# Start-up order of a fused encoder step: query projection moved ahead of the memory key/value projection, with matching slab order and prefetch

A Trainium2 kernel in Tile, reviewed for correctness before it was run.

## The reference

~~~python
import jax, jax.numpy as jnp
from jax import lax
import numpy as np
D_MODEL = 1024
BATCH = 1
SEQ = 1024
DEPTH = 1
DEC_BATCH = 1
DEC_SEQ = 32
PAST_LEN = 1024
CHUNK = 64
BR_WIDTH = D_MODEL // 4
N_BRANCH = 5
A_BLOCK = 128
A_GROUPS = 4
A_HEAD = BR_WIDTH // A_GROUPS
B_KERNEL = 31
C_KERNEL = 3
D_WINDOWS = (2, 4, 8, 16)
D_GROUPS = 4
D_GROUP_DIM = BR_WIDTH // D_GROUPS
D_HIST = max(D_WINDOWS) - 1
N_MEM = 256
X_HEADS = 4
X_HEAD_DIM = BR_WIDTH // X_HEADS
D_FF = ((8 * D_MODEL // 3 + 255) // 256) * 256
W_IN_COLS = 9 * BR_WIDTH
EPS = 1e-6
kernel_name = "hybrid_streaming_encoder_step"
def rmsnorm(x, g):
    x32 = x.astype(jnp.float32)
    y = x32 * lax.rsqrt(jnp.mean(x32 * x32, axis=-1, keepdims=True) + EPS) * g.astype(jnp.float32)
    return y.astype(x.dtype)
def layernorm(x, g, b):
    x32 = x.astype(jnp.float32)
    mu = jnp.mean(x32, axis=-1, keepdims=True)
    var = jnp.mean(jnp.square(x32 - mu), axis=-1, keepdims=True)
    y = (x32 - mu) * lax.rsqrt(var + EPS) * g.astype(jnp.float32) + b.astype(jnp.float32)
    return y.astype(x.dtype)
def causal_dwconv(x_ext, w):
    c = x_ext.shape[-1]
    return lax.conv_general_dilated(x_ext, w[:, None, :].astype(x_ext.dtype), (1,), 'VALID',
                                    dimension_numbers=('NWC', 'WIO', 'NWC'), feature_group_count=c)
def gmlp_spatial(v, ws, bs):
    bsz, L, _ = v.shape
    pad = (-L) % A_BLOCK
    vb = jnp.pad(v, ((0, 0), (0, pad), (0, 0))).reshape(bsz, -1, A_BLOCK, A_GROUPS, A_HEAD)
    idx = jnp.arange(A_BLOCK)
    mask = (idx[None, :] // CHUNK) <= (idx[:, None] // CHUNK)
    wm = jnp.where(mask[None], ws, jnp.zeros_like(ws))
    s = jnp.einsum('gij,bnjgc->bnigc', wm, vb) + bs.T[None, None, :, :, None]
    return s.reshape(bsz, -1, A_GROUPS * A_HEAD)[:, :L]
def multiscale_pool(d_ext, pos0, d_w, d_scale):
    bsz, Lx, _ = d_ext.shape
    L = Lx - D_HIST
    cs = jnp.cumsum(d_ext.astype(jnp.float32), axis=1)
    cs0 = jnp.concatenate([jnp.zeros((bsz, 1, BR_WIDTH), jnp.float32), cs], axis=1)
    pos = pos0 + jnp.arange(L)
    outs = []
    for g, w in enumerate(D_WINDOWS):
        sl = slice(g * D_GROUP_DIM, (g + 1) * D_GROUP_DIM)
        csg = cs0[:, :, sl]
        win_sum = csg[:, D_HIST + 1:D_HIST + 1 + L] - csg[:, D_HIST + 1 - w:D_HIST + 1 - w + L]
        cnt = jnp.minimum(w, pos + 1).astype(jnp.float32)[None, :, None]
        outs.append(win_sum / cnt - d_ext[:, D_HIST:, sl].astype(jnp.float32))
    pooled = jnp.stack(outs, axis=2).astype(d_ext.dtype)
    mixed = jnp.einsum('blgc,gcd->blgd', pooled, d_w).reshape(bsz, L, BR_WIDTH)
    return mixed * d_scale
def memory_attention(zq, mem_k, mem_v):
    bsz, L, _ = zq.shape
    q = zq.reshape(bsz, L, X_HEADS, X_HEAD_DIM)
    s = jnp.einsum('blhd,bmhd->bhlm', q, mem_k).astype(jnp.float32) * (X_HEAD_DIM ** -0.5)
    p = jax.nn.softmax(s, axis=-1)
    o = jnp.einsum('bhlm,bmhd->blhd', p, mem_v.astype(jnp.float32))
    return o.reshape(bsz, L, BR_WIDTH).astype(zq.dtype)
def memory_kv(mem, mem_norm_g, w_mem_kv):
    bsz = mem.shape[0]
    kv = rmsnorm(mem, mem_norm_g) @ w_mem_kv
    k = kv[..., :BR_WIDTH].reshape(bsz, N_MEM, X_HEADS, X_HEAD_DIM)
    v = kv[..., BR_WIDTH:].reshape(bsz, N_MEM, X_HEADS, X_HEAD_DIM)
    return k, v
def trunk_layer(x, pos0, hist_b, hist_c, hist_d, mem_k, mem_v, lp):
    (norm1_g, w_in, a_ln_g, a_ln_b, a_ws, a_bs, b_conv_w, b_conv_b, b_ln_g, b_ln_b,
     c_conv_w, d_w, d_scale, w_branch, w_gate, b_gate, w_out, norm2_g,
     w_ffn_gate, w_ffn_up, w_ffn_down) = lp
    W = BR_WIDTH
    xn = rmsnorm(x, norm1_g)
    z = xn @ w_in
    za, zb, zc, zd, zq = z[..., :2 * W], z[..., 2 * W:4 * W], z[..., 4 * W:7 * W], z[..., 7 * W:8 * W], z[..., 8 * W:]
    ga = jax.nn.gelu(za)
    ua = ga[..., :W]
    va = layernorm(ga[..., W:], a_ln_g, a_ln_b)
    oa = ua * gmlp_spatial(va, a_ws, a_bs)
    b_in = zb[..., :W] * jax.nn.sigmoid(zb[..., W:])
    b_ext = jnp.concatenate([hist_b, b_in], axis=1)
    ob = jax.nn.silu(layernorm(causal_dwconv(b_ext, b_conv_w) + b_conv_b, b_ln_g, b_ln_b))
    c_b, c_c, c_x = zc[..., :W], zc[..., W:2 * W], zc[..., 2 * W:]
    c_ext = jnp.concatenate([hist_c, c_c * c_x], axis=1)
    oc = c_b * causal_dwconv(c_ext, c_conv_w)
    d_ext = jnp.concatenate([hist_d, zd], axis=1)
    od = multiscale_pool(d_ext, pos0, d_w, d_scale)
    oe = memory_attention(zq, mem_k, mem_v)
    branches = (oa, ob, oc, od, oe)
    merged = jax.nn.sigmoid(xn @ w_gate[0] + b_gate[0]) * (branches[0] @ w_branch[0])
    for n in range(1, N_BRANCH):
        merged = merged + jax.nn.sigmoid(xn @ w_gate[n] + b_gate[n]) * (branches[n] @ w_branch[n])
    x = x + merged @ w_out
    hn = rmsnorm(x, norm2_g)
    x = x + (jax.nn.silu(hn @ w_ffn_gate) * (hn @ w_ffn_up)) @ w_ffn_down
    return x, va, b_ext[:, -(B_KERNEL - 1):], c_ext[:, -(C_KERNEL - 1):], d_ext[:, -D_HIST:]
def setup_inputs(seed: int = 0) -> dict:
    key = jax.random.key(seed)
    ks = iter(jax.random.split(key, 40))
    f32 = jnp.float32
    def nrm(shape, scale):
        return jax.random.normal(next(ks), shape, f32) * scale
    W = BR_WIDTH
    return {
        "x_prompt": nrm((BATCH, SEQ, D_MODEL), 1.0),
        "x_sample": nrm((DEC_BATCH, DEC_SEQ, D_MODEL), 1.0),
        "mem_prompt": nrm((BATCH, N_MEM, D_MODEL), 1.0),
        "cache_mem_k": nrm((DEPTH, DEC_BATCH, N_MEM, X_HEADS, X_HEAD_DIM), 1.0),
        "cache_mem_v": nrm((DEPTH, DEC_BATCH, N_MEM, X_HEADS, X_HEAD_DIM), 1.0),
        "state_conv_b": nrm((DEPTH, DEC_BATCH, B_KERNEL - 1, W), 0.5),
        "state_conv_c": nrm((DEPTH, DEC_BATCH, C_KERNEL - 1, W), 0.5),
        "state_pool_d": nrm((DEPTH, DEC_BATCH, D_HIST, W), 1.0),
        "norm1_g": 1.0 + nrm((DEPTH, D_MODEL), 0.05),
        "mem_norm_g": 1.0 + nrm((DEPTH, D_MODEL), 0.05),
        "w_in": nrm((DEPTH, D_MODEL, W_IN_COLS), D_MODEL ** -0.5),
        "a_ln_g": 1.0 + nrm((DEPTH, W), 0.05),
        "a_ln_b": nrm((DEPTH, W), 0.02),
        "a_ws": nrm((DEPTH, A_GROUPS, A_BLOCK, A_BLOCK), A_BLOCK ** -0.5),
        "a_bs": 1.0 + nrm((DEPTH, A_GROUPS, A_BLOCK), 0.1),
        "b_conv_w": nrm((DEPTH, B_KERNEL, W), B_KERNEL ** -0.5),
        "b_conv_b": nrm((DEPTH, W), 0.02),
        "b_ln_g": 1.0 + nrm((DEPTH, W), 0.05),
        "b_ln_b": nrm((DEPTH, W), 0.02),
        "c_conv_w": nrm((DEPTH, C_KERNEL, W), C_KERNEL ** -0.5),
        "d_w": nrm((DEPTH, D_GROUPS, D_GROUP_DIM, D_GROUP_DIM), D_GROUP_DIM ** -0.5),
        "d_scale": 1.0 + nrm((DEPTH, W), 0.1),
        "w_mem_kv": nrm((DEPTH, D_MODEL, 2 * W), D_MODEL ** -0.5),
        "w_branch": nrm((DEPTH, N_BRANCH, W, D_MODEL), W ** -0.5),
        "w_gate": nrm((DEPTH, N_BRANCH, D_MODEL, D_MODEL), D_MODEL ** -0.5),
        "b_gate": nrm((DEPTH, N_BRANCH, D_MODEL), 0.02),
        "w_out": nrm((DEPTH, D_MODEL, D_MODEL), 0.5 * D_MODEL ** -0.5),
        "norm2_g": 1.0 + nrm((DEPTH, D_MODEL), 0.05),
        "w_ffn_gate": nrm((DEPTH, D_MODEL, D_FF), D_MODEL ** -0.5),
        "w_ffn_up": nrm((DEPTH, D_MODEL, D_FF), D_MODEL ** -0.5),
        "w_ffn_down": nrm((DEPTH, D_FF, D_MODEL), 0.5 * D_FF ** -0.5),
        "final_norm_g": 1.0 + nrm((D_MODEL,), 0.05),
    }
def reference(x_prompt, x_sample, mem_prompt, cache_mem_k, cache_mem_v, state_conv_b, state_conv_c,
              state_pool_d, norm1_g, mem_norm_g, w_in, a_ln_g, a_ln_b, a_ws, a_bs, b_conv_w, b_conv_b,
              b_ln_g, b_ln_b, c_conv_w, d_w, d_scale, w_mem_kv, w_branch, w_gate, b_gate, w_out,
              norm2_g, w_ffn_gate, w_ffn_up, w_ffn_down, final_norm_g):
    dt = x_prompt.dtype
    xp, xs = x_prompt, x_sample
    mk_p, mv_p, cb_p, cc_p, pd_p = [], [], [], [], []
    av_s, cb_s, cc_s, pd_s = [], [], [], []
    for l in range(DEPTH):
        lp = (norm1_g[l], w_in[l], a_ln_g[l], a_ln_b[l], a_ws[l], a_bs[l], b_conv_w[l], b_conv_b[l],
              b_ln_g[l], b_ln_b[l], c_conv_w[l], d_w[l], d_scale[l], w_branch[l], w_gate[l], b_gate[l],
              w_out[l], norm2_g[l], w_ffn_gate[l], w_ffn_up[l], w_ffn_down[l])
        mk, mv = memory_kv(mem_prompt, mem_norm_g[l], w_mem_kv[l])
        hb0 = jnp.zeros((BATCH, B_KERNEL - 1, BR_WIDTH), dt)
        hc0 = jnp.zeros((BATCH, C_KERNEL - 1, BR_WIDTH), dt)
        hd0 = jnp.zeros((BATCH, D_HIST, BR_WIDTH), dt)
        xp, _, hb, hc, hd = trunk_layer(xp, 0, hb0, hc0, hd0, mk, mv, lp)
        mk_p.append(mk); mv_p.append(mv); cb_p.append(hb); cc_p.append(hc); pd_p.append(hd)
        xs, va, hb, hc, hd = trunk_layer(xs, PAST_LEN, state_conv_b[l], state_conv_c[l], state_pool_d[l],
                                         cache_mem_k[l], cache_mem_v[l], lp)
        av_s.append(va); cb_s.append(hb); cc_s.append(hc); pd_s.append(hd)
    y_prompt = rmsnorm(xp, final_norm_g)
    y_sample = rmsnorm(xs, final_norm_g)
    return (y_prompt, y_sample,
            jnp.stack(mk_p), jnp.stack(mv_p), jnp.stack(cb_p), jnp.stack(cc_p), jnp.stack(pd_p),
            jnp.stack(av_s), jnp.stack(cb_s), jnp.stack(cc_s), jnp.stack(pd_s))
_drawn_inputs = setup_inputs
def setup_inputs(seed=0):
    import zlib
    import numpy as np
    out = dict(_drawn_inputs(seed))
    spreads = {}
    factors = {'cache_mem_k': 2.725,
     'a_ln_b': 2.975,
     'a_bs': 3.396,
     'b_conv_b': 8.0,
     'b_ln_g': 6.459,
     'b_ln_b': 8.0,
     'b_gate': 8.0,
     'norm2_g': 3.294,
     'state_conv_c': 3.098,
     'state_pool_d': 2.7,
     'd_scale': 3.099}
    for name, (base, spread) in spreads.items():
        noise = np.random.default_rng([zlib.crc32(name.encode()), seed]).standard_normal(out[name].shape)
        drawn = base * np.exp(spread * noise) if base else spread * noise
        out[name] = __import__('jax').numpy.asarray(drawn.astype(out[name].dtype))
    for name, factor in factors.items():
        out[name] = (out[name] * factor).astype(out[name].dtype)
    return out
~~~

## The kernel before

This version passed the check below.

Parts that the change does not touch are left out, as marked.

~~~python
from contextlib import ExitStack
import concourse.bass as bass
import concourse.tile as tile
from concourse import mybir
from concourse.masks import make_identity
from concourse._compat import with_exitstack
F32 = mybir.dt.float32
F32R = mybir.dt.float32r
AF = mybir.ActivationFunctionType
ALU = mybir.AluOpType
AX = mybir.AxisListType
P = 128
D = 1024
KT = D // P
SEQ = 1024
DEC = 32
T = SEQ + DEC
NC = 2
H = T // 2
Q = H // 2
QP = SEQ // 4
QD = DEC // 4
BW = 256
NMEM = 256
HD = 64
FF = 2816
FT = FF // P
STD = 1
HL = 6
BRANCHES = (4, 2, 0, 3, 1)
GROUPS = ((0, 8), (8, 8), (16, 6))
HB, HC, HDP = 30, 2, 15
WINDOWS = (2, 4, 8, 16)
EPS = 1e-6
WARM = 10
PASSES = ((0, 0), (0, 1), (1, 0))
EXT = HB + SEQ + HB + DEC
TOKENS = ((0, 0, P), (0, P, P), (1, 0, P), (1, P, P), (None, QP, QD))
_WIDTHS = (
    ("g1", KT), ("gm", KT), ("g2", KT), ("gf", KT), ("bw", 2 * 31), ("bb", 2),
    ("bg", 2), ("bn", 2), ("cw", 2 * 3), ("ds", 2), ("gb", 5 * KT),
)
COL = {}
# ... lines 44 to 47 left out
NCOL = _at
# ... lines 49 to 51 left out
def trunk_kernel(ctx: ExitStack, tc: tile.TileContext, a: dict, o: dict):
    nc = tc.nc
    const = ctx.enter_context(tc.tile_pool(name="const", bufs=1))
    wpool = ctx.enter_context(tc.tile_pool(name="wpool", bufs=3))
    upool = ctx.enter_context(tc.tile_pool(name="upool", bufs=1))
    tpool = ctx.enter_context(tc.tile_pool(name="tpool", bufs=4))
    small = ctx.enter_context(tc.tile_pool(name="small", bufs=3))
    dpool = ctx.enter_context(tc.tile_pool(name="dpool", bufs=1, space=bass.MemoryType.DRAM))
    bpool = ctx.enter_context(tc.tile_pool(name="bpool", bufs=1))
    stage = ctx.enter_context(ExitStack())
    epool = stage.enter_context(tc.tile_pool(name="epool", bufs=2))
    banks = stage.enter_context(ExitStack())
    psum = [banks.enter_context(tc.tile_pool(name="ps1", bufs=1, space=bass.MemoryType.PSUM)), 4, 2]
    def unit(dt, name):
        return upool.tile([P, 2, H], dt, name=name, tag="u", bufs=32)
    def bank(name="ps"):
        return psum[0].tile([P, 512], F32, name=name, tag="ps", bufs=psum[1])
    def banks2(name, n=Q):
        return psum[0].tile([P, 2, 512], F32, name=name, tag="pd", bufs=psum[2])[:, :, :n]
    def temp(name):
        return tpool.tile([P, H], F32, name=name, tag="t")
    slabs = []
    def want(key, idx, width=1024):
        slabs.append((key, idx, width))
    state = {"loaded": 0, "split": 0, "used": 0}
    raws, parts = {}, {}
    def load_raw():
        i = state["loaded"]
        state["loaded"] += 1
        key, idx, width = slabs[i]
        if i in (2, 3):
            raws[i] = wpool.tile([P, 2, 512], F32, name=f"raw{i}", tag="hl", bufs=HL).rearrange("p a b -> p (a b)")
        else:
            raws[i] = wpool.tile([P, 1024], F32, name=f"raw{i}", tag="raw", bufs=2)
        nc.sync.dma_start(raws[i][:, :width], a[key][idx][:, :width])
    def part(name):
        return wpool.tile([P, 2, 512], F32R, name=name, tag="hl", bufs=HL)
    def split_slab():
        i = state["split"]
        state["split"] += 1
        width = slabs[i][2]
        if slabs[i][0] == "w_dn" and width < 1024:
            if i % 2 == 0:
                state["pair"] = unit(F32R, f"hl{i}_1")
            first = part(f"hl{i}_0") if i < len(slabs) - 2 else unit(F32R, f"hl{i}_0")[:, :, :512]
            parts[i] = [first, state["pair"][:, :, i % 2 * 256 : i % 2 * 256 + 256]]
        else:
            parts[i] = [part(f"hl{i}_{s}") for s in range(2)]
        raw = raws.pop(i)
        for s in range(2):
            n = min(512, width - 512 * s)
            split(parts[i][s][:, :, :n], raw[:, 512 * s : 512 * s + n])
    def slab():
        i = state["used"]
        state["used"] += 1
        end = state["end"]
        while state["split"] < min(end, i + 2):
            while state["loaded"] <= state["split"]:
                load_raw()
            split_slab()
        while i > 3 and state["loaded"] < min(end, state["split"] + 2):
            load_raw()
        return parts.pop(i)
    def split(hl, src, scale=None, engine=None):
        if scale is not None and engine is nc.vector:
            nc.vector.tensor_scalar(hl[:, 0], src, scale, None, op0=ALU.mult)
        elif scale is not None:
            nc.scalar.activation(hl[:, 0], src, AF.Copy, scale=scale)
        if scale is None:
            nc.scalar.activation(hl[:, 0], src, AF.Copy)
            nc.vector.tensor_tensor(hl[:, 1], src, hl[:, 0].bitcast(F32), op=ALU.subtract)
        else:
            nc.vector.scalar_tensor_tensor(
                hl[:, 1], src, scale, hl[:, 0].bitcast(F32), op0=ALU.mult, op1=ALU.subtract
            )
    def product(ps, pairs, start=True, stop=True):
        n = len(pairs) * len(PASSES)
        i = 0
        for w, x in pairs:
            for wi, xi in PASSES:
                if len(ps.shape) == 2:
                    outs = ((ps, x(xi)),)
                else:
                    outs = [(ps[:, q], x(xi)[:, q * Q : q * Q + Q]) for q in range(2)]
                for out, rhs in outs:
                    nc.tensor.matmul(
                        out, w(wi), rhs, start=start and i == 0, stop=stop and i == n - 1,
                        skip_group_check=not (start and stop),
                    )
                i += 1
    def wview(w):
        return lambda i, k: w[k // 4][:, i, k % 4 * P : k % 4 * P + P]
    for i in range(4):
        want("w_kv", i)
    for i in (16, 17, 6, 4, 7, 5, 10, 12, 11, 13, 8, 9, 0, 1):
        want("w_in", i)
    for i in (0, 1):
        want("w_va", i)
    for i in (14, 15):
        want("w_in", i)
    for n in BRANCHES[:-1]:
        for s in range(2):
            want("w_branch", n * 2 + s)
    state["end"] = len(slabs)
    for mt in range(KT):
        want("w_out", mt)
    for f in range(STD):
        want("w_fg", f)
        want("w_fu", f)
    ffn_slabs = len(slabs)
    for g, (f0, fn) in enumerate(GROUPS):
        for mt in range(KT):
            want("w_dn", g * KT + mt, fn * P)
    vec = const.tile([P, NCOL], F32, name="vec")
    nc.scalar.dma_start(vec, a["vec"])
    def col(name, i=0, rows=slice(0, P)):
        return vec[rows, COL[name] + i : COL[name] + i + 1]
    mhl = [unit(F32R, f"mem{k}") for k in range(KT // 2)]
    mhl = [mhl[k // 2][:, :, k % 2 * Q : k % 2 * Q + NMEM] for k in range(KT)]
    memr = [epool.tile([P, 4, NMEM], F32, name=f"memr{i}", tag="ext") for i in range(2)]
    for i in range(2):
        for h in range(2):
            nc.sync.dma_start(memr[i][:, 2 * h : 2 * h + 2], a["memT"][2 * i + h])
            if h == 0:
                load_raw()
    for i in range(2):
        for k in range(4 * i, 4 * i + 4):
            split(mhl[k], memr[i][:, k % 4], col("gm", k))
        split_slab()
    load_raw()
    load_raw()
    xu = [[None] * (KT // 2) for _ in range(NC)]
    def load_x(c, pairs=range(KT // 2)):
        for kp in pairs:
            xu[c][kp] = unit(F32, f"x{c}_{kp}")
            nc.sync.dma_start(xu[c][kp], a["x"][:, 2 * kp : 2 * kp + 2, c])
    load_x(0, (0, 1))
    load_raw()
    load_x(0, (2, 3))
    load_raw()
    ones = const.tile([P, P], F32, name="ones")
    nc.vector.memset(ones, 1.0)
    idle = bank("idle")
    for i in range(WARM):
        nc.tensor.matmul(idle[:, :P], ones, ones, start=True, stop=True)
    ident = const.tile([P, P], F32, name="ident")
    make_identity(nc, ident)
    warm = const.tile([P, 1], F32, name="warm")
    nc.scalar.activation(warm, ones[:, 0:1], AF.Copy)
    ws_t = const.tile([P, 4, P], F32, name="ws_t", tag="ws")
    rcnt = const.tile([P, 2, 16], F32, name="rcnt")
    ckv = unit(F32, "ckv")
    ckT, cv = ckv[:, :, :NMEM], ckv[:, :, Q : Q + BW]
    def load_constants():
        nc.gpsimd.memset(ws_t[64:P, :, 0:64], 0.0)
        nc.sync.dma_start(ckT, a["ckT"])
        nc.sync.dma_start(cv, a["cv"])
        nc.sync.dma_start(rcnt, a["rcnt"])
        nc.sync.dma_start(ws_t[0:64], a["ws_t"][0:64])
        nc.sync.dma_start(ws_t[64:P, :, 64:P], a["ws_t"][64:P, :, 64:P])
    def rsqrt(r, v, t):
        nc.scalar.activation(t, v, AF.Sqrt)
# ... lines 214 to 220 left out
    def factors(squares, over, tiles=TOKENS, by=None, wide=True, late=False, narrow=False):
        k = len(tiles)
        ps = bank("fm")
        v, t, r = (small.tile([P, k], F32, name=n) for n in ("fv", "ft", "fr"))
        rows = [n if q is not None else 2 * n for q, _, n in tiles]
        whole = sum(n == P for n in rows)
        for i, at in enumerate(tiles):
            for s in squares:
                src = columns(s, at)
                if at[0] is None:
                    side = small.tile([P, rows[i]], F32, name="fc", bufs=1)
                    nc.vector.tensor_copy(quarters(side), src)
                    src = side
                nc.tensor.matmul(
                    ps[: rows[i], i : i + 1], src, ones[:, 0:1], start=s is squares[0], stop=s is squares[-1]
                )
# ... lines 237 to 249 left out
        def diagonals():
            diag = temp("diag")
            for i, at in enumerate(tiles):
                n = rows[i]
                dst, src = columns(diag[:n], at), ident[:n, :n]
# ... lines 255 to 258 left out
        early = None if late else diagonals()
        def spread():
            diag = early or diagonals()
            if narrow:
                ps = [bank(f"fs{q}") for q in range(2 if len(tiles) > 3 else 1)]
            else:
                ps = banks2("fs", max(t0 + n for _, t0, n in tiles))
            for i, (q, t0, n) in enumerate(tiles):
                for q in (0, 1) if q is None else (q,):
                    nc.tensor.matmul(
                        ps[q][:, t0 : t0 + n] if narrow else ps[:, q, t0 : t0 + n], ones[: rows[i]], diag[: rows[i], q * Q + t0 : q * Q + t0 + n],
                        start=True, stop=True,
                    )
            return ps
        return r, spread
    kvps = [bank(f"kv{m}") for m in range(2)]
    for i in range(4):
        if i == 0:
            w = slab()
        else:
            w = nxt
        for m in range(2):
            for kk in range(2):
                k = 2 * i + kk
                for j, (xi, wi) in enumerate(PASSES):
                    nc.tensor.matmul(
                        kvps[m], mhl[k][:, xi, m * P : (m + 1) * P], w[kk][:, wi],
                        start=(k == 0 and j == 0), stop=(k == KT - 1 and j == 2),
                    )
        if i < 3:
            nxt = slab()
    xn = [[None] * KT for _ in range(NC)]
    r1 = unit(F32, "r1")
    r1 = [r1[:, c] for c in range(NC)]
    def x_parts(c):
        for k in range(KT):
            xn[c][k] = unit(F32R, f"xn{c}_{k}")
            split(xn[c][k], xu[c][k // 2][:, k % 2], col("g1", k), nc.vector if c == 1 else None)
    def add_square(dst, src, first, name, engine=nc.vector):
        if first:
            nc.scalar.activation(dst, src, AF.Square)
        else:
            sq = temp(name)
            sq = sq[:, : src.shape[-1]]
            nc.scalar.activation(sq, src, AF.Square)
            engine.tensor_tensor(dst, dst, sq, op=ALU.add)
    def x_squares(c):
        for k in range(KT):
            add_square(r1[c], xu[c][k // 2][:, k % 2], k == 0, "sq1")
    spreads = [None] * NC
    def x_factor(c):
        spreads[c] = factors([r1[c]], D, late=True, narrow=True)[1]
    def x_spread(c):
        for q_, ps in enumerate(spreads[c]()):
            nc.scalar.copy(r1[c][:, q_ * Q : q_ * Q + Q], ps[:, :Q])
    x_parts(0)
    load_x(1)
    x_parts(1)
    load_constants()
    def runner(*gens):
        gens = list(gens)
        left = [0.0]
        def step(n=1):
            left[0] += n
            while gens and left[0] > 0:
                try:
                    left[0] -= next(gens[0]) or 1
                except StopIteration:
                    gens.pop(0)
        def drain():
            while gens:
                step()
        step.drain = drain
        return step
    def projected(w, c, x):
        ps = banks2("z")
        product(ps, [(lambda i, k=k: w(i, k), lambda i, k=k: x[c][k][:, i]) for k in range(KT)])
        return ps
    def project(evac, x, steps=lambda: None):
        w = wview(slab())
        for c in range(NC):
            ps = projected(w, c, x)
            steps()
            evac(c, ps)
    def pieces(c, hist):
        return (
            (slice(0, QP), hist + c * 2 * QP, 2 * QP),
            (slice(QP, Q), hist + SEQ + hist + c * 2 * QD, 2 * QD),
        )
    q = [unit(F32, f"q{c}") for c in range(NC)]
    wq = [wview(slab())]
    late = state["end"]
    state["end"] = state["split"]
    wq.append(wview(slab()))
    state["end"] = late
    for c in range(NC):
        for j in range(2):
            ps = projected(wq[j], c, xn)
            if c == 1 and j == 0:
                split_slab()
            nc.scalar.copy(quarters(q[c][:, j]), ps)
            if c == j == 1:
                x_factor(0)
            if j == 0:
                x_squares(c)
    del wq
    msum = small.tile([P, 2, 2], F32, name="msum", bufs=1)
    for m in range(2):
        for h in range(2):
            mt_ = temp(f"memk{m}{h}")[:, :512]
            nc.sync.dma_start(mt_, a["mem"][m][:, h * 512 : (h + 1) * 512])
            nc.scalar.activation(mt_, mt_, AF.Square, accum_out=msum[:, m, h : h + 1])
    mv_, mt2, mr = (small.tile([P, 2], F32, name=n, bufs=1) for n in ("mv_", "mt2", "mr"))
    nc.vector.tensor_tensor(mv_, msum[:, :, 0], msum[:, :, 1], op=ALU.add)
    nc.vector.tensor_scalar(mv_, mv_, 1.0 / D, EPS, op0=ALU.mult, op1=ALU.add)
    rsqrt(mr, mv_, mt2)
    kv = unit(F32, "kvs")
    kv = [kv[:, m, :512] for m in range(2)]
    vhl = unit(F32R, "vhl")
    vhl = [vhl[:, :, m * Q : m * Q + BW] for m in range(2)]
    for m in range(2):
        nc.vector.tensor_scalar(kv[m], kvps[m], mr[:, m : m + 1], None, op0=ALU.mult)
        nc.sync.dma_start(o["mk"][m], kv[m][:, :BW])
        nc.sync.dma_start(o["mv"][m], kv[m][:, BW:])
        split(vhl[m], kv[m][:, BW:])
    del memr, mhl, xu
    br = {n: [None] * NC for n in range(5)}
    HEAD = (slice(0, HD), slice(HD, P))
    ks = [unit(F32R, f"ks{i}").rearrange("p a b -> p (a b)")[:, :1024] for i in range(2)]
    ks = [k.rearrange("p (a h m) -> p a h m", a=2, h=2) for k in ks]
    qs = [[None] * 2 for _ in range(NC)]
    q_dec = const.tile([P, 2, DEC], F32, name="q_dec")
    def attention():
        tps = bank("kTp")
        for m in range(2):
            for pr in range(2):
                nc.tensor.transpose(tps[:, pr * NMEM + m * P :][:, :P], kv[m][:, pr * P : (pr + 1) * P], ident)
        tv = tps.rearrange("p (a b) -> p a b", a=2)
        for h in range(2):
            rows, other = HEAD[h], HEAD[1 - h]
            hi = ks[0][rows, :, h]
            nc.scalar.activation(hi, tv[rows], AF.Copy)
            nc.scalar.activation(ks[0][other, :, h], tv[rows], AF.Copy)
            for dst in (rows, other):
                nc.vector.tensor_tensor(ks[1][dst, :, h], tv[rows], hi.bitcast(F32), op=ALU.subtract)
        for c in range(NC):
            for i in range(2):
# ... lines 406 to 418 left out
        def weights(c, pr, t0, n):
            mx = small.tile([P, 2], F32, name="mx")
            sm = small.tile([P, 2], F32, name="sm")
            pe = temp("pe")
            pe = [pe[:n, h * Q : h * Q + NMEM] for h in range(2)]
            if n == DEC:
                sc = [bank(f"sd{h}")[:n, :NMEM] for h in range(2)]
                for h in range(2):
                    nc.tensor.matmul(sc[h], q_dec[HEAD[h], pr], ckT[HEAD[h], pr], start=True, stop=True)
                    nc.vector.reduce_max(mx[:n, h : h + 1], sc[h], axis=AX.X)
            else:
                both = bank("sc").rearrange("p (h m) -> p h m", h=2)
                sc = [both[:, h] for h in range(2)]
                for h in range(2):
                    for i in range(2):
                        nc.tensor.matmul(
                            sc[h], qs[c][pr][:, h, t0 : t0 + n], ks[i][:, pr, h], start=(i == 0), stop=(i == 1)
                        )
                nc.vector.reduce_max(mx, both, axis=AX.X)
            nc.vector.tensor_scalar(mx[:n], mx[:n], -0.125, None, op0=ALU.mult)
            for h in range(2):
# ... lines 440 to 446 left out
        def turn(pe, pt, pts, t0, n):
            tp = bank("tp")
            for h in range(2):
                for m in range(2):
                    nc.tensor.transpose(
                        tp[:, (2 * h + m) * P : (2 * h + m) * P + n], pe[h][:, m * P : (m + 1) * P], ident[:n, :n]
                    )
# ... lines 454 to 467 left out
        def values(c, pr, pt):
            for h in range(2):
                ov = bank("ov")[:HD]
                hc = slice((2 * pr + h) * HD, (2 * pr + h + 1) * HD)
                product(
                    ov, [(lambda i, m=m: vhl[m][:, i, hc], lambda i, m=m: pt[h][i][:, m, :512]) for m in range(2)]
                )
                to_branch(c, pr, h, slice(0, QP), quarters(ov))
        def values_dec(pr, pts):
            for h in range(2):
                ov = bank("ov")[:HD, :DEC]
                hc = slice((2 * pr + h) * HD, (2 * pr + h + 1) * HD)
                for m in range(2):
                    nc.tensor.matmul(ov, cv[:, m, hc], pts[:, 2 * h + m], start=(m == 0), stop=(m == 1))
                for c in range(NC):
                    to_branch(c, pr, h, slice(QP, Q), quarters(ov[:, c * 2 * QD : (c + 1) * 2 * QD]))
# ... lines 484 to 486 left out
        for s in range(len(work) + 2):
            if s >= 6 and s % 4 == 2 and s - 3 < 16:
                values(*work[s - 3][:2], pt)
                pt = None
# ... lines 491 to 509 left out
    xs_d = [dpool.tile([P, 2, H], F32, name=f"xs_d{k}", tag=f"xs_d{k}") for k in range(KT)]
    x_raw = {}
    def load_again(c, kp):
        x_raw[c, kp] = unit(F32, f"xr{c}_{kp}")
        nc.gpsimd.dma_start(x_raw[c, kp], a["x"][:, 2 * kp : 2 * kp + 2, c])
    def rescale(c):
        for kp in range(KT // 2):
            raw = x_raw.pop((c, kp))
            for i in range(2):
                k = 2 * kp + i
                nc.vector.scalar_tensor_tensor(
                    raw[:, i], raw[:, i], col("g1", k), r1[c], op0=ALU.mult, op1=ALU.mult
                )
                xs[c][k] = unit(F32R, f"xs{c}_{k}")
                split(xs[c][k], raw[:, i])
                nc.gpsimd.dma_start(xs_d[k][:, c], raw[:, i])
            at = c * KT // 2 + kp + 2
            if at < KT:
                load_again(at // (KT // 2), at % (KT // 2))
            yield
    b_ext = bpool.tile([P, 2, EXT], F32, name="b_ext", tag="b_ext")
    BP = HB + DEC
# ... lines 532 to 536 left out
    for j in range(2):
        wb_ = [wview(slab()) for _ in range(2)]
        for c in range(NC):
            ps = projected(wb_[0], c, xn)
            if j == c == 0:
                x_spread(0)
# ... lines 543 to 548 left out
            nc.scalar.activation(sb, sb, AF.Sigmoid)
            ps = projected(wb_[1], c, xn)
            if j == c == 0:
                x_factor(1)
            else:
                again()
# ... lines 555 to 558 left out
            ):
                nc.vector.tensor_tensor(
                    quarters(b_ext[:, j, d : d + n]), ps[:, :, s], quarters(sb)[:, :, s], op=ALU.mult
                )
    xn = None
    for c in range(NC):
        for i in range(2):
# ... lines 566 to 568 left out
    def conv_b(c):
        t0, n = ((0, BP + SEQ // 2), (BP + SEQ // 2, SEQ // 2))[c]
        for j in range(2):
            y = bpool.tile([P, SEQ // 2 + HB + DEC], F32, name=f"by{j}_{t0}", tag="by")[:, :n]
            def tap(k):
                return b_ext[:, j, t0 + k : t0 + k + n]
            nc.scalar.activation(y, tap(HB), AF.Identity, bias=col("bb", j), scale=col("bw", 31 * j + HB))
            for k in range(HB - 1, -1, -1):
                dst = tap(0) if k == 0 else y
                nc.vector.scalar_tensor_tensor(
                    dst, tap(k), col("bw", 31 * j + k), y, op0=ALU.mult, op1=ALU.add
                )
                yield 0.85
    ob_s = const.tile([P, 2, DEC], F32, name="ob_s")
    def norm_b(c):
# ... lines 584 to 587 left out
        yield
        ps = bank("lm")
        nc.tensor.matmul(ps[:, :w], ones, sm, start=True, stop=True)
        for j in range(2):
            nc.vector.scalar_tensor_tensor(ys[j], ps[:, :w], -1.0 / BW, ys[j], op0=ALU.mult, op1=ALU.add)
# ... lines 593 to 597 left out
        yield 2
        spread = factors([sm], BW, [(0, t, min(P, w - t)) for t in range(0, w, P)], narrow=True)[1]
        sm = None
        yield 2
# ... lines 602 to 607 left out
        for j in range(2):
            s = ob_s[:, j] if c is None else temp("bs")[:, :w]
            nc.scalar.activation(s, ys[j], AF.Sigmoid, bias=col("bn", j), scale=col("bg", j))
            nc.vector.tensor_scalar(ys[j], ys[j], col("bg", j), col("bn", j), op0=ALU.mult, op1=ALU.add)
            nc.vector.tensor_tensor(s, ys[j], s, op=ALU.mult)
            if c is not None:
                dst = br[1][c][j].rearrange("p i (q n) -> p i q n", q=2)
                split(dst[:, :, :, :QP], quarters(s))
                split(dst[:, :, :, QP:], quarters(ob_s[:, j, c * 2 * QD : (c + 1) * 2 * QD]))
            yield
    def own_b(c):
        raws_ = {}
        def load(mt):
            if mt < KT:
                raws_[mt] = fpool.tile([P, 2, P], F32, name=f"wr{c}_{mt}", tag="wr", bufs=2)
                nc.sync.dma_start(
                    raws_[mt],
                    a["w_branch"][2 + mt // 4].rearrange("p (k n) -> p k n", k=2)[:, :, mt % 4 * P : (mt % 4 + 1) * P],
                )
        def weights(mt):
            w = fpool.tile([P, 2, 2, P], F32R, name=f"wp{c}_{mt}", tag="wp", bufs=2)
            split(w, raws_.pop(mt))
            load(mt + 2)
            return w
# ... lines 632 to 636 left out
        for mt in range(KT):
# ... lines 638 to 640 left out
            for q_ in range(2):
                cols = slice(q_ * Q, q_ * Q + Q)
                ps = bank("pb")[:, :Q]
                product(
                    ps, [(lambda i, k=k: w[:, i, k], lambda i, k=k: br[1][c][k][:, i, cols]) for k in range(2)]
                )
                nc.scalar.copy(out[:, cols], ps)
                if q_ == 1:
                    nc.gpsimd.dma_start(pb_d[1][mt][:, c], out)
                yield 0.9
        br[1][c] = None
    def side_by_side(*gens):
        gens = list(gens)
        while gens:
            cost = 0
            for g in tuple(gens):
# ... lines 657 to 666 left out
    c_ext = epool.tile([P, 2, EXT], F32, name="c_ext", tag="ext")
# ... lines 668 to 671 left out
    def keep(j, c, ps):
        for s, d, n in pieces(c, HC):
            nc.scalar.copy(quarters(c_ext[:, j, d : d + n]), ps[:, :, s])
    def extend(j, c, ps):
        for s, d, n in pieces(c, HC):
# ... lines 677 to 681 left out
    def conv_c(j, c):
        for s, d, n in pieces(c, HC):
            y = quarters(br[2][c][:, j])[:, :, s]
            def tap(k):
                return quarters(c_ext[:, j, d - HC + k : d - HC + k + n])
            nc.scalar.activation(y, tap(0), AF.Copy, scale=col("cw", 3 * j))
            for k in range(1, HC + 1):
                nc.vector.scalar_tensor_tensor(y, tap(k), col("cw", 3 * j + k), y, op0=ALU.mult, op1=ALU.add)
    for j in range(2):
        wc_ = [wview(slab()) for _ in range(2)]
        for c in range(NC):
            for i, evac in enumerate((keep, extend)):
                ps = projected(wc_[i], c, xs)
                if j == c == 0:
                    again()
# ... lines 697 to 701 left out
    again.drain()
    del r1
    nc.scalar.dma_start(o["cc_p"], c_ext[:, :, SEQ : SEQ + HC])
    nc.scalar.dma_start(o["cc_s"], c_ext[:, :, SEQ + HC + DEC : SEQ + 2 * HC + DEC])
# ... lines 706 to 710 left out
    TILES = [(c, q_ * Q + t0, n) for c in range(NC) for q_, t0, n in TOKENS if n == P] + [(None, 0, DEC)]
# ... lines 712 to 721 left out
    for k in range(KT):
        for c in range(NC):
            for i in range(2):
                nc.scalar.copy(
                    quarters(xd[:, k, i, c * 2 * QD : (c + 1) * 2 * QD]), quarters(xs[c][k][:, i])[:, :, QP:].bitcast(F32)
                )
    a_const = unit(F32, "a_const")
    ln_a, bs_b = a_const[:, :, :BW], a_const[:, :, BW : BW + P]
    nc.sync.dma_start(ln_a[:, 0], a["a_ln_g"].partition_broadcast(P))
    nc.sync.dma_start(ln_a[:, 1], a["a_ln_b"].partition_broadcast(P))
    nc.sync.dma_start(bs_b, a["bs_b"])
    full = len(TILES) - 1
    va_all = epool.tile([P, 2, EXT], F32, name="va_all", tag="ext").rearrange("p a b -> p (a b)")
    va = [va_all[:, i * BW : (i + 1) * BW] for i in range(full)] + [const.tile([P, BW], F32, name="va_dec")]
    stats = const.tile([P, len(TILES), 2], F32, name="stats")
    nc.gpsimd.memset(stats, 1.0)
    wv = [slab() for _ in range(2)]
    for i, (c, t0, n) in enumerate(TILES):
        ps = bank("va")[:n, :BW]
        def tokens(i_, k):
            return xd[:, k, i_] if c is None else xs[c][k][:, i_, t0 : t0 + n]
        product(
            ps,
            [
# ... lines 746 to 751 left out
        st = small.tile([P, 6], F32, name="st")
        nc.vector.bn_stats(st[:n], va[i][:n])
        nc.vector.bn_aggr(stats[:n, i], st[:n])
    del wv
    def spatial():
        v, t, r = (small.tile([P, len(TILES)], F32, name=n, bufs=1) for n in ("av", "at", "ar"))
# ... lines 758 to 769 left out
        def mix(i):
            c, t0, n = TILES[i]
            sp = bank("sp")
            for j in range(2):
                nc.tensor.matmul(
                    sp[:, j * 256 : j * 256 + 2 * n], va[i][:n, j * P : (j + 1) * P],
                    ws_t[:n, 2 * j : 2 * j + 2, :n], start=True, stop=True,
# ... lines 777 to 802 left out
    att_bg.drain()
    del ks, qs, kv, vhl, q, ckT, cv
    banks.close()
    psum[:] = [
        ctx.enter_context(tc.tile_pool(name="ps2", bufs=1, space=bass.MemoryType.PSUM, reuse_waits="tile")), 2, 3
    ]
    d_ext = epool.tile([P, 2, EXT], F32, name="d_ext", tag="ext")
    LD = HDP + SEQ + HDP + DEC
    nc.gpsimd.memset(d_ext[:, :, 0:HDP], 0.0)
    nc.gpsimd.dma_start(d_ext[:, :, HDP + SEQ : HDP + SEQ + HDP], a["st_d"])
    for j in range(2):
        def place(c, ps):
            for s, d, n in pieces(c, HDP):
                nc.scalar.copy(quarters(d_ext[:, j, d : d + n]), ps[:, :, s])
        project(place, xs, lambda: (a_bg(), b_bg(1.7)))
    nc.scalar.dma_start(o["pd_p"], d_ext[:, :, SEQ : SEQ + HDP])
# ... lines 819 to 821 left out
    def pool_d():
        for j in range(2):
            tmp = epool.tile([P, 2, EXT], F32, name=f"d_t{j}", tag="ext")
# ... lines 825 to 841 left out
            yield
            for h, (rows, s) in enumerate(((lower, s0), (upper, s1))):
                wdw = WINDOWS[2 * j + h]
                head = temp(f"dh{j}{h}")
# ... lines 846 to 854 left out
    def mix_d():
        for c in range(NC):
            br[3][c] = unit(F32, f"od{c}")
        for j in range(2):
            for c in range(NC):
                ps = banks2("dm")
                for s, d, n in pieces(c, HDP):
                    for qq in range(2):
                        nc.tensor.matmul(
                            ps[:, qq, s], dwd[:, j], d_ext[:, j, d + qq * n // 2 : d + (qq + 1) * n // 2],
                            start=True, stop=True,
                        )
                nc.scalar.activation(quarters(br[3][c][:, j]), ps, AF.Copy, scale=col("ds", j))
                yield
    def to_parts(n):
        for c in range(NC):
            src = br[n][c]
            br[n][c] = []
            for j in range(2):
                hl = unit(F32R, f"br{n}_{c}_{j}")
                split(hl, src[:, j])
                br[n][c].append(hl)
            yield
    NAMES = ("b11", "b21", "b22", "x6", "x5", "x7", "t4")
    def combine(X, tiles):
        for j in range(KT // 2):
# ... lines 881 to 886 left out
            for n, src in (("x6", b22), ("x5", b11), ("x7", b12), ("t4", b21)):
                X[n][j] = unit(F32R, f"{n}_{j}")
                split(X[n][j], src)
                yield 0.5
    def sides(X, parts_):
        for j in range(KT // 2):
            X["b11"][j], X["b21"][j], X["b22"][j] = parts_[0][j], parts_[0][j + KT // 2], parts_[1][j + KT // 2]
    pb_d = [
        [dpool.tile([P, 2, H], F32, name=f"pb_d{n}_{mt}", tag=f"pb_d{n}_{mt}") for mt in range(KT)] for n in range(5)
    ]
    wide = []
    def branch(n, bg, wides=()):
        for mt in range(KT):
            if mt % 4 == 0:
                wb = slab()
            ms = slice((mt % 4) * P, (mt % 4 + 1) * P)
            for c in range(NC):
                pb = banks2("pb")
                product(
                    pb, [(lambda i, k=k: wb[k][:, i, ms], lambda i, k=k: br[n][c][k][:, i]) for k in range(2)]
                )
                if mt * NC + c in wides:
                    if len(wide) % 4 == 0:
                        four = epool.tile([P, 2, EXT], F32, name=f"pb4_{n}_{mt}", tag="ext")
# ... lines 911 to 919 left out
    X = {n: [None] * (KT // 2) for n in NAMES}
# ... lines 921 to 924 left out
    ORDER = (("a11", "b11"), ("a12", "b21"), ("s2", "x6"), ("s1", "x5"), ("s3", "x7"), ("s4", "b22"), ("a22", "t4"))
    def load_pair(pairs, fraws, p):
# ... lines 927 to 929 left out
        for key, idx in pairs[p][1:]:
            r = wpool.tile([P, 1024], F32, name=f"fr{p}", tag="raw", bufs=2)
            nc.sync.dma_start(r, a[key][idx])
            fraws[p].append(r)
    def pair_parts(pairs, fraws):
        for p in range(len(pairs)):
# ... lines 936 to 939 left out
            def add(n, one, two, into=None):
                src[n] = fpool.tile([P, 512], F32, name=f"{n}_{p}", tag="s", bufs=2) if into is None else into
# ... lines 942 to 955 left out
    AHEAD = HL - 1
# ... lines 957 to 979 left out
    dwd = const.tile([P, 4, P], F32, name="dwd", tag="ws")[:, :2]
# ... lines 981 to 1010 left out
    fpool = ctx.enter_context(tc.tile_pool(name="fpool", bufs=1, reuse_waits="tile"))
# ... lines 1012 to 1027 left out
    mg_d = [dpool.tile([P, 2, H], F32, name=f"mg_d{mt}", tag=f"mg_d{mt}") for mt in range(KT)]
# ... lines 1029 to 1037 left out
    def load_acc(*mts):
        pair = None
        for mt in mts:
            if mt // 2 % 2 == 0:
                acc[mt] = unit(F32, f"acc{mt}")
            else:
                if pair is None:
                    pair = bpool.tile([P, 2, EXT], F32, name=f"acc{mt}", tag="b_ext").rearrange("p a b -> p (a b)")
                acc[mt] = pair[:, mt % 2 * 2 * H : (mt % 2 + 1) * 2 * H].rearrange("p (c n) -> p c n", c=2)
            nc.gpsimd.dma_start(acc[mt], mg_d[mt])
    def gate_pair(i, hooks):
        p, n = steps[i]
        t = {m: fpool.tile([P, H], F32, name=f"{m}_{i}", tag="ft", bufs=4) for m in ("u2", "p5")}
# ... lines 1051 to 1089 left out
        def c21(ps):
            merge(1, 0, fpool.tile([P, H], F32, name=f"p4_{i}", tag="ft", bufs=4), ps)
# ... lines 1092 to 1099 left out
    def merged_parts(*mts):
        for mt in mts:
            src = mraw.pop(mt)
            for c in range(NC):
                merged[c][mt] = unit(F32R, f"mg{c}_{mt}")
                split(merged[c][mt], src[:, c])
    def parts_ahead(end):
        state["end"] = end
        load_raw()
# ... lines 1109 to 1138 left out
    X = None
    x1 = [None] * KT
    x1_d = [dpool.tile([P, 2, H], F32, name=f"x1_d{mt}", tag=f"x1_d{mt}") for mt in range(KT)]
# ... lines 1142 to 1154 left out
    def pre_sums(c):
        r, spread = factors([r2[c]], 2 * P)
        r_pre[c] = const.tile([P, len(TOKENS)], F32, name=f"r_pre{c}")
# ... lines 1158 to 1182 left out
    h_d = [dpool.tile([P, 2, H], F32, name=f"h_d{f}", tag=f"h_d{f}") for f in range(FT)]
# ... lines 1184 to 1208 left out
    X = {n: [None] * (KT // 2) for n in NAMES}
# ... lines 1210 to 1215 left out
    def swiglu_pair(f, hooks):
        t = {n: fpool.tile([P, H], F32, name=f"{n}_{f}", tag="ft", bufs=4) for n in ("u2", "p5")}
# ... lines 1218 to 1244 left out
    hu, hp = {}, {}
    def load_h(ks):
        for f in ks:
            hu[f] = unit(F32, f"hu{f}")
# ... lines 1249 to 1330 left out
_OUTS = {
# ... lines 1332 to 1394 left out
def kernel(**inputs):
# ... lines 1396 to 1400 left out
    a = {k: nc.dram_tensor(f"in_{k}", v.shape, F32, kind="ExternalInput").ap() for k, v in arrays.items()}
    o = {k: nc.dram_tensor(f"out_{k}", s, F32, kind="ExternalOutput").ap() for k, s in _OUTS.items()}
# ... lines 1403 to 1408 left out
    def rows(v):
        return np.ascontiguousarray(v.transpose(2, 1, 0).reshape(1, 1, -1, BW))
    def kv(v):
        return v.reshape(1, 1, NMEM, 4, HD)
    return (
# ... lines 1414 to 1420 left out
~~~

## The change

The change lets the tensor engine start on the query projection, which needs only `x` and two `w_in` slabs, before the memory key/value projection. The slab list now begins with `w_in` 16 and 17, and all `x` tiles are requested early, with the `memT` loads behind them. The two query column blocks are accumulated together, pair of k-tiles by pair, so matmuls can follow the splitting of `x` as it arrives. The memory operands are split while the second token half is projected, and the ordinary `raw` ring replaces the two raw slabs that had borrowed `hl` slots.

~~~diff
--- before.py
+++ after.py
@@ -78,12 +78,9 @@
     def load_raw():
         i = state["loaded"]
         state["loaded"] += 1
         key, idx, width = slabs[i]
-        if i in (2, 3):
-            raws[i] = wpool.tile([P, 2, 512], F32, name=f"raw{i}", tag="hl", bufs=HL).rearrange("p a b -> p (a b)")
-        else:
-            raws[i] = wpool.tile([P, 1024], F32, name=f"raw{i}", tag="raw", bufs=2)
+        raws[i] = wpool.tile([P, 1024], F32, name=f"raw{i}", tag="raw", bufs=2)
         nc.sync.dma_start(raws[i][:, :width], a[key][idx][:, :width])
     def part(name):
         return wpool.tile([P, 2, 512], F32R, name=name, tag="hl", bufs=HL)
     def split_slab():
@@ -108,9 +105,9 @@
         while state["split"] < min(end, i + 2):
             while state["loaded"] <= state["split"]:
                 load_raw()
             split_slab()
-        while i > 3 and state["loaded"] < min(end, state["split"] + 2):
+        while i > 1 and state["loaded"] < min(end, state["split"] + 2):
             load_raw()
         return parts.pop(i)
     def split(hl, src, scale=None, engine=None):
         if scale is not None and engine is nc.vector:
@@ -140,11 +137,13 @@
                     )
                 i += 1
     def wview(w):
         return lambda i, k: w[k // 4][:, i, k % 4 * P : k % 4 * P + P]
+    for i in (16, 17):
+        want("w_in", i)
     for i in range(4):
         want("w_kv", i)
-    for i in (16, 17, 6, 4, 7, 5, 10, 12, 11, 13, 8, 9, 0, 1):
+    for i in (6, 4, 7, 5, 10, 12, 11, 13, 8, 9, 0, 1):
         want("w_in", i)
     for i in (0, 1):
         want("w_va", i)
     for i in (14, 15):
@@ -165,31 +164,22 @@
     vec = const.tile([P, NCOL], F32, name="vec")
     nc.scalar.dma_start(vec, a["vec"])
     def col(name, i=0, rows=slice(0, P)):
         return vec[rows, COL[name] + i : COL[name] + i + 1]
-    mhl = [unit(F32R, f"mem{k}") for k in range(KT // 2)]
-    mhl = [mhl[k // 2][:, :, k % 2 * Q : k % 2 * Q + NMEM] for k in range(KT)]
-    memr = [epool.tile([P, 4, NMEM], F32, name=f"memr{i}", tag="ext") for i in range(2)]
-    for i in range(2):
-        for h in range(2):
-            nc.sync.dma_start(memr[i][:, 2 * h : 2 * h + 2], a["memT"][2 * i + h])
-            if h == 0:
-                load_raw()
-    for i in range(2):
-        for k in range(4 * i, 4 * i + 4):
-            split(mhl[k], memr[i][:, k % 4], col("gm", k))
-        split_slab()
-    load_raw()
-    load_raw()
     xu = [[None] * (KT // 2) for _ in range(NC)]
     def load_x(c, pairs=range(KT // 2)):
         for kp in pairs:
             xu[c][kp] = unit(F32, f"x{c}_{kp}")
             nc.sync.dma_start(xu[c][kp], a["x"][:, 2 * kp : 2 * kp + 2, c])
-    load_x(0, (0, 1))
+    load_x(0, (0,))
     load_raw()
-    load_x(0, (2, 3))
     load_raw()
+    load_x(0, (1, 2, 3))
+    load_x(1)
+    memr = [epool.tile([P, 4, NMEM], F32, name=f"memr{i}", tag="ext") for i in range(2)]
+    for i in range(2):
+        for h in range(2):
+            nc.sync.dma_start(memr[i][:, 2 * h : 2 * h + 2], a["memT"][2 * i + h])
     ones = const.tile([P, P], F32, name="ones")
     nc.vector.memset(ones, 1.0)
     idle = bank("idle")
     for i in range(WARM):
@@ -270,29 +260,13 @@
                         start=True, stop=True,
                     )
             return ps
         return r, spread
-    kvps = [bank(f"kv{m}") for m in range(2)]
-    for i in range(4):
-        if i == 0:
-            w = slab()
-        else:
-            w = nxt
-        for m in range(2):
-            for kk in range(2):
-                k = 2 * i + kk
-                for j, (xi, wi) in enumerate(PASSES):
-                    nc.tensor.matmul(
-                        kvps[m], mhl[k][:, xi, m * P : (m + 1) * P], w[kk][:, wi],
-                        start=(k == 0 and j == 0), stop=(k == KT - 1 and j == 2),
-                    )
-        if i < 3:
-            nxt = slab()
     xn = [[None] * KT for _ in range(NC)]
     r1 = unit(F32, "r1")
     r1 = [r1[:, c] for c in range(NC)]
-    def x_parts(c):
-        for k in range(KT):
+    def x_parts(c, ks=range(KT)):
+        for k in ks:
             xn[c][k] = unit(F32R, f"xn{c}_{k}")
             split(xn[c][k], xu[c][k // 2][:, k % 2], col("g1", k), nc.vector if c == 1 else None)
     def add_square(dst, src, first, name, engine=nc.vector):
         if first:
@@ -310,12 +284,13 @@
         spreads[c] = factors([r1[c]], D, late=True, narrow=True)[1]
     def x_spread(c):
         for q_, ps in enumerate(spreads[c]()):
             nc.scalar.copy(r1[c][:, q_ * Q : q_ * Q + Q], ps[:, :Q])
-    x_parts(0)
-    load_x(1)
+    x_parts(0, (0, 1))
+    split_slab()
+    split_slab()
+    x_parts(0, range(2, KT))
     x_parts(1)
-    load_constants()
     def runner(*gens):
         gens = list(gens)
         left = [0.0]
         def step(n=1):
@@ -345,24 +320,57 @@
             (slice(0, QP), hist + c * 2 * QP, 2 * QP),
             (slice(QP, Q), hist + SEQ + hist + c * 2 * QD, 2 * QD),
         )
     q = [unit(F32, f"q{c}") for c in range(NC)]
-    wq = [wview(slab())]
     late = state["end"]
     state["end"] = state["split"]
-    wq.append(wview(slab()))
+    wq = [wview(slab()) for _ in range(2)]
     state["end"] = late
+    load_raw()
+    load_raw()
+    load_constants()
+    mhl = [unit(F32R, f"mem{k}") for k in range(KT // 2)]
+    mhl = [mhl[k // 2][:, :, k % 2 * Q : k % 2 * Q + NMEM] for k in range(KT)]
     for c in range(NC):
+        both = [banks2("z") for _ in range(2)]
+        for kp in range(KT // 2):
+            for j in range(2):
+                product(
+                    both[j],
+                    [
+                        (lambda i, k=k: wq[j](i, k), lambda i, k=k: xn[c][k][:, i])
+                        for k in (2 * kp, 2 * kp + 1)
+                    ],
+                    start=kp == 0, stop=kp == KT // 2 - 1,
+                )
         for j in range(2):
-            ps = projected(wq[j], c, xn)
-            if c == 1 and j == 0:
-                split_slab()
-            nc.scalar.copy(quarters(q[c][:, j]), ps)
-            if c == j == 1:
-                x_factor(0)
-            if j == 0:
-                x_squares(c)
+            nc.scalar.copy(quarters(q[c][:, j]), both[j])
+        x_squares(c)
+        if c == 0:
+            for k in range(KT):
+                split(mhl[k], memr[k // 4][:, k % 4], col("gm", k))
+                if k == 3:
+                    split_slab()
+    del both
     del wq
+    kvps = [bank(f"kv{m}") for m in range(2)]
+    for i in range(4):
+        if i == 0:
+            w = slab()
+        else:
+            w = nxt
+        for m in range(2):
+            for kk in range(2):
+                k = 2 * i + kk
+                for j, (xi, wi) in enumerate(PASSES):
+                    nc.tensor.matmul(
+                        kvps[m], mhl[k][:, xi, m * P : (m + 1) * P], w[kk][:, wi],
+                        start=(k == 0 and j == 0), stop=(k == KT - 1 and j == 2),
+                    )
+        if i < 3:
+            nxt = slab()
+        if i == 1:
+            x_factor(0)
     msum = small.tile([P, 2, 2], F32, name="msum", bufs=1)
     for m in range(2):
         for h in range(2):
             mt_ = temp(f"memk{m}{h}")[:, :512]
~~~

## The check

The check is the build for the chip, then a run in the instruction-level simulator with its race detector on. The run must end, and the outputs must be finite and agree with the reference within bounds. The ways it can end:

A. it passes
B. a data race: two accesses to the same memory (SBUF, PSUM or DRAM) that nothing orders, a PSUM bank conflict among them
C. a semaphore race: a wait that different increments can meet, or an increment or clear that is not ordered with a wait and can change what the wait sees
D. deadlock or hang: instructions wait on each other for ever, whether the build finds the cycle, the simulator stops, or the run times out
E. NaN or inf turns up in an output or on the way
F. wrong values: finite, but they differ from the reference by more than the check allows
G. a read of memory that was never written or still holds another tile's data, or an access out of bounds
H. the build refuses the kernel: no space, an operand or instruction that the hardware rules do not allow, or a check of the builder such as low-precision accumulation
I. the chip stops the program with an error

## The review, before the run

The riskiest area is bookkeeping: slab order against use order, then slots per tag, then the interleaved PSUM groups.

**Slab order.** The list is now `w_in` 16, 17, `w_kv` 0–3, `w_in` 6, 4, and so on.
- Two `load_raw()` and two `split_slab()` calls give loaded = split = 2 before `wq`.
- With `state["end"] = state["split"]` = 2, both `slab()` calls (i = 0, 1) skip the split loop and the `i > 1` prefetch. They pop parts 0 and 1, which are `w_in` 16 and 17.
- Two more loads make loaded = 4, and `split_slab()` at `k == 3` makes split = 3 (`w_kv` 0).
- The kv loop calls `slab()` with i = 2, 3, 4, 5. These return `w_kv` 0, 1, 2, 3 and end at used 6, split 7, loaded 9.
- The next consumer gets slab 6, `w_in` 6, as before. Total count and parity are unchanged, so the `i % 2` rule for `w_dn` is unaffected.

**Tag `raw`, 2 slots.** Loaded never exceeds split + 2. Each new load follows in code the split that frees its slot: raw2 after split 0, raw4 after split 2, raw6 after split 4.

**Tag `hl`, HL = 6.**
- Parts 0, 1 and 2 fill exactly six slots while both halves of the query projection run.
- Slab 3 is split only in the first kv `slab()`, after the last reader of part 0. Slabs 3 and 4 take the slots of parts 0 and 1.
- Slab 5 follows the kv i = 0 matmuls, and slab 6 follows i = 1. Every release comes from earlier code, so no slot cycle forms.

**Tag `u`, 32 slots.** First writes run x 8, xn 16, ckv 1, q0, r1, mhl 4, q1: exactly 32 even if nothing were released. `kvs` and `vhl` are numbers 33 and 34. They can take the `x` slots, whose last readers are `x_parts` and `x_squares`, or the `mhl` slots after the kv matmuls. None of those readers depends on `kvs`.

**Tags `ext` and `t`.** `memr0` and `memr1` take the two `ext` slots and are fully read by the `mhl` splits before `c_ext` exists. The square temporaries are short-lived with four slots.

**PSUM.**
- `both` takes both `pd` tiles, four banks. The c = 1 pair waits on the two `nc.scalar.copy(quarters(q[c][:, j]), both[j])`, which depend only on c = 0 matmuls.
- Tag `ps` has idle, kv0, kv1, fm: four slots. `idle` has no reader beyond its own matmuls.

**Interleaved accumulation, the least trusted place.**
- Each `both[j][:, q]` has a 2 KiB bank to itself, holding 264 columns. The Trainium skill's PSUM page says a starting matmul clears written-bits over its whole bank in the quadrants it writes. Here no other group shares that bank.
- `start=start and i == 0` fires only at `kp == 0`, once for each q. `stop` fires only at `kp == 3`, `i == 5`. The group check is skipped for all partial calls.
- The k and pass order equals that of `projected`, so the sums are the same.
- `fm` from `x_factor(0)` opens while the kv groups are open, but in another bank.

**Python scope.** The lambdas capture `wq`, `j` and `c` but run inside `product` at once. `del wq` on a captured name is legal, and `k=k` is bound by default. The parameter `ks` of `x_parts` shadows a later local harmlessly.

**Uninitialised reads.** `x_parts(0, (0, 1))` needs only `xu[0][0]`. `r1[0]` is complete from `x_squares(0)` before `x_factor(0)`. `load_constants()` is later, but its readers (attention, spatial mix, pooling) are later still. `mhl` pieces cover 256 of 264 columns, and only those are read.

**Ordering and races.** All tiles and waits come from Tile, with no hand-written semaphores. No DRAM buffer gains a new access pattern.

**Numerics.** Scales, split scheme and pass list are untouched.

Chances: A 93%, B 1%, C 0.5%, D 2.5%, E 0.5%, F 1%, G 0.5%, H 1%, I 0%.

Forecast: A.

## The result

The version passed the check. It also gave the right result on a Trainium2 chip.

## Which parts matter

Each of these was run through the same check:

- the change without its part at lines 82 to 85 (from `if i in (2, 3):`) of the kernel before: passed the check

## Why

**Slab order.** `slab()` hands out parts by position, so the order of the `want` calls must equal the order of use. `w_in` 16 and 17 are now wanted first, and `wq = [wview(slab()) for _ in range(2)]` takes positions 0 and 1. Two loads and two splits come before it. `state["end"] = state["split"]` makes the limit 2, so neither call loads or splits anything.

The next two loads and the split at `k == 3` give loaded 4, split 3. The memory loop takes positions 2 to 5 and leaves used 6, split 7, loaded 9. The first `w_in` slab after it is then position 6, as before. Had `w_kv` stayed first in the list, the query projection would have used memory weights and given finite, wrong numbers (not run).

**Slots of `hl`.** Parts 0, 1 and 2 fill the six slots. Part 3 is split in the first memory `slab()`, which stands in code after the last query matmul that reads part 0. Parts 3 and 4 take the slots of parts 0 and 1, and parts 5 and 6 take the slots of parts 2 and 3, whose last readers are the matmuls of memory trips 0 and 1; both splits stand in code after those matmuls.

The run with lines 82 to 85 kept decides one point. There raw 2 and raw 3 also take `hl` slots. The split of slab 2 stands at `k == 3` of the `c == 0` trip. It must wait for a slot of part 0 or 1, whose last readers, the `c == 1` query matmuls, stand later in code.

That version passed. The later matmuls do not need slab 2, and their operands and the release of their banks come from earlier code, so they can go ahead, and no cycle forms. Moving these raw slabs to the `raw` ring is therefore not what makes the change correct. Whether it changes the time is not shown.

**Slots of `raw`.** Each load past the second follows in code the split that frees its slot: raw 2 follows split 0 and raw 4 follows split 2. Lowering the prefetch limit to `i > 1` lets the prefetch start at position 2; the bound `state["split"] + 2` in the same loop, which the change leaves alone, keeps loaded at most split + 2.

**Slots of `u`.** The eight `x`, sixteen `xn`, four `mhl`, two `q`, `r1` and `ckv` tiles make 32, the whole tag. `kvs` and `vhl` come next and need a release. The `x` tiles supply it once `x_parts` and `x_squares` have read them, and both stand before `kvs`.

**Interleaved sums.** Each `both[j][:, q]` lies in its own bank. The Trainium skill's page on PSUM says that a first matmul clears the written-bits of the whole bank in the quadrants it writes, so a group that starts in the same bank and quadrants while another is open would spoil the sum of the open one.

`start=kp == 0` lets only the first pair open the group, and `stop=kp == KT // 2 - 1` closes it at the last. With the default `start=True` on every call, each pair would overwrite the one before, and `q` would hold the last two k-tiles only (not run).

**Banks.** The `pd` tag has two tiles of two banks, both taken by `both`. The `c == 1` pair waits for the `c == 0` copies, which need only `c == 0` matmuls. The tag `ps` holds `idle`, two `kv` and `fm`: four of four. `x_factor(0)` stands after both `x_squares` calls, so `r1[0]` is complete.

**Not settled.** Apart from lines 82 to 85, no part was taken out alone. The reasons above come from reading and counting, and the lines left out were not checked.

## On a chip

The version also gave the right result on a Trainium2 chip, so the values are not left to the simulator alone. The number of chip runs, the inputs used and the time gained by the new order are not shown.

## The review in hindsight

The forecast was right. The deciding step was the slab count, "These return `w_kv` 0, 1, 2, 3 and end at used 6, split 7, loaded 9", joined with the slot counts for `hl` and `u`. It also named the interleaved accumulation as least trusted and closed it with one bank per group and the `kp` flags.

One argument was right but rested on a condition stricter than a pass requires. The review closed the `hl` question with "Every release comes from earlier code, so no slot cycle forms." That is true of the changed version.

It is not necessary, however. In the run with lines 82 to 85 kept, the split of slab 2 waits for a release by matmuls later in code, and that run passed. The sharper question is whether the later reader depends on the waiting write, directly or through other slots. Here it does not.

## What to carry to other kernels

When a change reorders work fed by a positional queue, replay the counters for loaded, split and used up to the first consumer that was not moved, and compare the position with the old one. When tiles of a tag fill all its slots, name for the next tile which reader frees a slot. When several sums are interleaved, check that none starts in the same PSUM bank and quadrants while another is open there, and that no matmul after a sum's first carries the start flag.
